# A change to a kernel

A Trainium2 kernel in raw Bass. Each change is traced through the code before it is run; then its result is given, and at the end why.

## The inputs

From the reference program:

~~~python
D_MODEL = 1024
BATCH = 1
SEQ = 1024
DEPTH = 2
N_MIXERS = 2
N_RET_LAYERS = (DEPTH + N_MIXERS - 1) // N_MIXERS
N_NA_LAYERS = DEPTH // N_MIXERS
MIX_WIDTH = D_MODEL
MEM_LEN = 256
MEM_HEADS = 4
MEM_WIDTH = D_MODEL // 4
MEM_HEAD_DIM = MEM_WIDTH // MEM_HEADS
TOK_WIDTH = MIX_WIDTH - MEM_WIDTH
RET_HEADS = 6
RET_HEAD_DIM = TOK_WIDTH // RET_HEADS
RET_CHUNK = 128
RET_ROPE_BASE = 10000.0
GN_EPS = 1e-5
NA_HEADS = 12
NA_HEAD_DIM = TOK_WIDTH // NA_HEADS
GRID_W = 64
NA_WIN_R = 8
NA_WIN_C = 16
NA_QB = 16
NA_KB = 32
FFN_HIDDEN = ((8 * D_MODEL + 3 * 256 - 1) // (3 * 256)) * 256
EPS = 1e-6
kernel_name = "hybrid_retention_natten_memory_encoder"
_drawn_inputs = setup_inputs
def setup_inputs(seed: int = 0) -> dict:
    key = jax.random.key(seed)
    ks = jax.random.split(key, 16)
    f32 = jnp.float32
    x = jax.random.normal(ks[0], (BATCH, SEQ, D_MODEL), f32)
    mem = jax.random.normal(ks[1], (BATCH, MEM_LEN, D_MODEL), f32)
    norm_g = 1.0 + 0.02 * jax.random.normal(ks[2], (DEPTH, 4, D_MODEL), f32)
    mem_norm_g = 1.0 + 0.02 * jax.random.normal(ks[3], (D_MODEL,), f32)
    mem_w_kv = jax.random.normal(ks[4], (D_MODEL, 2 * MEM_WIDTH), f32) * D_MODEL ** -0.5
    ret_w_in = jax.random.normal(ks[5], (N_RET_LAYERS, D_MODEL, 4 * TOK_WIDTH + MEM_WIDTH), f32) * D_MODEL ** -0.5
    ret_w_out = jax.random.normal(ks[6], (N_RET_LAYERS, MIX_WIDTH, D_MODEL), f32) * MIX_WIDTH ** -0.5
    ret_gn_g = 1.0 + 0.02 * jax.random.normal(ks[7], (N_RET_LAYERS, TOK_WIDTH), f32)
    ret_gn_b = 0.02 * jax.random.normal(ks[8], (N_RET_LAYERS, TOK_WIDTH), f32)
    base = jnp.log(-jnp.log(1.0 - 2.0 ** (-5.0 - jnp.arange(RET_HEADS, dtype=f32))))
    ret_decay = base[None, None, :] + 0.05 * jax.random.normal(ks[9], (N_RET_LAYERS, 2, RET_HEADS), f32)
    na_w_in = jax.random.normal(ks[10], (N_NA_LAYERS, D_MODEL, 3 * TOK_WIDTH + MEM_WIDTH), f32) * D_MODEL ** -0.5
    na_w_out = jax.random.normal(ks[11], (N_NA_LAYERS, MIX_WIDTH, D_MODEL), f32) * MIX_WIDTH ** -0.5
    na_rpb = 0.1 * jax.random.normal(ks[12], (N_NA_LAYERS, NA_HEADS, 2 * NA_WIN_R - 1, 2 * NA_WIN_C - 1), f32)
    ffn_w_in = jax.random.normal(ks[13], (DEPTH, D_MODEL, 2 * FFN_HIDDEN), f32) * D_MODEL ** -0.5
    ffn_w_out = jax.random.normal(ks[14], (DEPTH, FFN_HIDDEN, D_MODEL), f32) * FFN_HIDDEN ** -0.5
    return {"x": x, "mem": mem, "norm_g": norm_g, "mem_norm_g": mem_norm_g, "mem_w_kv": mem_w_kv,
            "ret_w_in": ret_w_in, "ret_w_out": ret_w_out, "ret_gn_g": ret_gn_g, "ret_gn_b": ret_gn_b,
            "ret_decay": ret_decay, "na_w_in": na_w_in, "na_w_out": na_w_out, "na_rpb": na_rpb,
            "ffn_w_in": ffn_w_in, "ffn_w_out": ffn_w_out}
def setup_inputs(seed=0):
    import zlib
    import numpy as np
    out = dict(_drawn_inputs(seed))
    spreads = {}
    factors = {'mem_norm_g': 8.0, 'ret_gn_g': 12.435, 'ret_gn_b': 26.221, 'na_rpb': 25.409}
    for name, (base, spread) in spreads.items():
        noise = np.random.default_rng([zlib.crc32(name.encode()), seed]).standard_normal(out[name].shape)
        drawn = base * np.exp(spread * noise) if base else spread * noise
        out[name] = __import__('jax').numpy.asarray(drawn.astype(out[name].dtype))
    for name, factor in factors.items():
        out[name] = (out[name] * factor).astype(out[name].dtype)
    return out
~~~

## The kernel

This version passes the check below. Parts that the changes do not touch are left out, as marked.

~~~python
import math
import numpy as np
from contextlib import ExitStack
import concourse.bass as bass
from concourse import mybir
P = 128
D = 1024
KD = D // P
SEQ = 1024
HALF = SEQ // 2
TT = HALF // P
MEM = 256
RH = 6
HP = 6
ROWS, GW = 16, 64
TOK_TILES = 8
WARM = 24
FIRST_LO = 6
WR, WC = 8, 16
HID = 2816
KH = HID // P
RING = 3
UW = 1024
QR, QC = 4, 16
KR = WR + QR - 1
K_ROW, K_ROWS = (0, 0, 4, 8), (WR, KR, KR, WR)
K_COL, K_COLS = (0, 8, 24, 40), (24, 32, 32, 24)
KSUM = sum(K_COLS)
COLS = (0, 3, 1, 2)
BIAS_AT = (0, 24, 48, 80)
MASK_AT = (0, 24, 48, 48)
MASKW = 80
OFFS = 12
BIASW = 40
RPB_PAD = 64
VB = HP * P // 2
U_MEM = 0
U_RET = U_MEM + 4
U_RETH = U_RET + 2
U_OUT0 = U_RETH + 4 * RH
U_NA = U_OUT0 + 2 * KD
U_V = U_NA + 2
V_K = (0, 1, 2, 3, 1, 0)
U_NAH = U_V + 2 * len(V_K)
U_OUT1 = U_NAH + 2 * HP
U_END = U_OUT1 + 2 * KD
# ... lines 47 to 53 stand in the diff
    rows, at = [], 0
    for order in (range(4), range(4 * RH + 2), 2 * list(range(KD)), range(2),
                  V_K + tuple(4 + k for k in V_K), range(2 * HP), 2 * list(range(KD))):
        rows += [at + r for r in order]
        at += max(order) + 1
    return rows
K2 = KH // 2
N_IN_FF = 7 * KH
N_OUT_FF = 7 * K2
SLOTS = 6
OP_SLOT = (1, 4, 2, 5, 0, 3)
PAIR_AT = 2
PAIR_SLOT = ((0, 3), (1, 4), (2, 5))
A_OF = {"1": 0, "2": 1, "7": 2, "3": 3, "6": 4, "5": 5, "4": 6}
FIRST_ORDER, ORDER = "76543", "1627543"
NPRE = 6
BY_TILE = 4
EARLY_IN = ((0, "1"), (1, "1"), (0, "2"), (1, "2"), (2, "1"), (2, "2"), (3, "1"), (4, "1"), (3, "2"), (5, "1"), (4, "2"), (5, "2"))
OUT_ORDER = "1765432"
def products():
    main = [(j, p) for j in range(KH) for p in (FIRST_ORDER if j < NPRE else ORDER)]
    main.remove((0, "3"))
    main.insert(main.index((1, "7")) + 1, (0, "3"))
    return list(EARLY_IN) + main
def trunk_program(nc, wpack, w1, w2, x, mem, x_cols, mem_cols, gains, gain_rows, gn, decay, rpb, ropes, decay_consts, na_masks, ident_c, out):
    F32, F32R, BF16 = mybir.dt.float32, mybir.dt.float32r, mybir.dt.bfloat16
    ACT = mybir.ActivationFunctionType
    ALU = mybir.AluOpType
    AX = mybir.AxisListType
    ROW = unit_rows()
    assert len(ROW) == U_END
    h_dram = nc.dram_tensor("h_scratch", [SEQ, D], F32).ap()
    cat_dram = nc.dram_tensor("cat_scratch", [2, KD, P, SEQ], F32).ap()
    memkv_dram = nc.dram_tensor("memkv_scratch", [P, 1024], F32).ap()
    hs_dram = nc.dram_tensor("hidden_scratch", [7, K2, P, HALF], F32).ap()
    PR = products()
    QI = {jp: q for q, jp in enumerate(PR)}
    rpb_n = 12 * 15 * 31
    vw_dram = nc.dram_tensor("value_scratch", [KSUM * ROWS, HP * P], F32)
    rpb_dram = nc.dram_tensor("rpb_scratch", [RPB_PAD + rpb_n + RPB_PAD], F32)
    KB = 1024
    base = (nc.sbuf_base + 31) // 32 * 32
    def at(name, shape, dt, off):
        return nc.alloc_sbuf_tensor_at(name, shape, dt, offset=base + off)
    stage = at("stage", [P, RING, UW], F32, 0)
    whi = at("whi", [P, RING, UW], F32R, 12 * KB)
    wlo = at("wlo", [P, RING, UW], F32R, 24 * KB)
    SM = 36 * KB
    ident = at("ident", [P, P], F32, SM)
    sumsq = at("sumsq", [P, 72], F32, SM + 512)
    msq = at("msq", [P, 72], F32, SM + 800)
    rstd = at("rstd", [P, 72], F32, SM + 1088)
    gT = at("gT", [P, 5, KD], F32, SM + 1376)
    gnT = at("gnT", [P, 2, RH], F32, SM + 1536)
    lgb = at("lgb", [P, 12], F32, SM + 1600)
    lg = at("lg", [P, 2, RH], F32, SM + 1664)
    kdec = at("kdec", [P, 2, RH], F32, SM + 1728)
    cdec = at("cdec", [P, 2, RH], F32, SM + 1792)
    negmax = at("negmax", [P, 4, 2], F32, SM + 1920)
    rowsum = at("rowsum", [P, 4, 2], F32, SM + 1952)
    rowinv = at("rowinv", [P, 4, 2], F32, SM + 1984)
    stats = at("stats", [P, 8, 6], F32, SM + 2048)
    mv = at("mv", [P, 8, 2], F32, SM + 2240)
    gvar = at("gvar", [P, 8], F32, SM + 2304)
    grstd = at("grstd", [P, 8], F32, SM + 2336)
    minus_half = at("minus_half", [P, 8], F32, SM + 2368)
    maxraw = at("maxraw", [P, 4, 2], F32, SM + 2400)
    colc = at("colc", [P, 8], F32, SM + 2528)
    kprod = at("kprod", [P, 2, RH], F32, SM + 2432)
    halfsq = at("halfsq", [P, 12], F32, SM + 2560)
    Z = SM + 3 * KB
    fac8 = at("fac8", [P, TOK_TILES], F32, SM + 2624)
    Y = at("Y", [P, TT, D], F32, Z)
    vfb = at("vfb", [P, 8, 2, P], F32, Z)
    qfb = at("qfb", [P, 2, SEQ], F32, Z)
    kTn = at("kTn", [P, 2, SEQ], F32, Z)
    OC = at("OC", [P, 2, SEQ], F32, Z + 8 * KB)
    Hb = at("Hb", [P, TT, D], F32, Z + 16 * KB)
    gB = at("gB", [P, D], F32, Z + 32 * KB)
    junk = [at("junk0", [P, D], BF16, Z + 36 * KB), at("junk1", [P, D], BF16, Z + 166 * KB)]
    X = Z + 38 * KB
# ... lines 135 to 147 left out
    u2 = at("u2", [P, HALF], F32, X + 122 * KB)
# ... lines 149 to 204 left out
    with ExitStack() as ctx:
# ... lines 206 to 246 left out
        q_sum, q_hi, q_lo, q_lo_dve, q_used = (sem(n) for n in ("q_sum", "q_hi", "q_lo", "q_lo_dve", "q_used"))
# ... lines 248 to 309 left out
        def stored(c):
            return 16 * len([b for b in range(c % 2, c + 1, 2) if b not in DIRECT])
        def unit_bank(n):
            return 2 * (n % 2)
        def banks(r):
            return 4 + r % 2, 6, 7
        def memory_scores(r):
            return PS[:, 4:6, MEM * (r % 2):MEM * (r % 2) + MEM]
        def window(t):
            rows, cols = t // 4, COLS[t % 4]
            return rows, cols, K_ROWS[rows], K_COLS[cols]
        def bias_rows(table, hp, v, first, n):
            w, at_v = K_COLS[COLS[v]], BIAS_AT[v] * (OFFS if table is TB else KR)
            return table[:, hp % 2, at_v + first * w:at_v + (first + n) * w]
        def chunks(t):
            rows, cols, n, w = window(t)
            return [(4 * cols + K_ROW[rows] // QR + c, w * min(QR, n - QR * c)) for c in range((n + QR - 1) // QR)]
        def value_unit(s, u):
            return U_V + len(V_K) * (s // 2) + (2 * (s % 2) + u)
        def value_done(s, i):
            if s % 2 and i == TT - 1:
                return USED[value_unit(s, TT - 1)]
            return v_mm, TT * s + i + 1 - s // 2
        def last_use(s, u):
            return s % 2 == 1 or u < 2
        FIRST = [(s, u, i) for s in range(4) for u in range(4) for i in range(TT)]
        FIRST += [(U_NAH + p // KD, p % KD) for p in range(2 * KD + 1)]
        def first_at(t, steps):
            cost = [VB + 32 if len(item) == 3 else HALF + 32 for item in FIRST]
            return [item for at, item in enumerate(FIRST) if sum(cost[:at]) * steps // sum(cost) == t]
        SPLIT_AT = (-3, -1, 1, 3, 6, 9, 13, 15)
        LO_AT = (-3, 0, 2, 4, 8, 10, 14, 16)
        def next_unit(T):
            return U_NAH + 2 * (T // ROWS + 1) + (T % ROWS) // KD
        def pieces_at(t, total, steps, early=0):
            left = total - early
            return range(early + left * t // steps, early + left * (t + 1) // steps) if t < steps else range(0)
        def units_done(t, total, steps, early=0):
            return [u for u in range(total // KD) if KD * u + KD - 1 in pieces_at(t, total, steps, early)]
        def steps(run):
            return run[1] + 3
        LAST = ROWS + 4
        def w_slot(n):
            return n % RING
        def w_cols(n):
            return slice(0, 2 * VB if U_V <= n < U_NAH else UW)
        def w_come(n):
            return 16 * (1 + sum(w_slot(m) == w_slot(n) for m in range(n)))
        def split_count(n):
            return n + 1 - (len(RET_BLOCKS) if n >= U_OUT0 else 0)
        def ret_op(q):
            return q // 7, RET_ORDER[q % 7]
        def ret_units(r):
            return U_RETH + 4 + 2 * r, U_RETH + 5 + 2 * r
        def ret_place(q):
            return (wop_a[:, 0, :, :], wop_b[:, 0, :, :], wop_a[:, 1, :, :], wop_b[:, 1, :, :])[q % 4]
        def ret_sum(p):
            return {"5": wsum_a[:, 0, :], "6": wsum_a[:, 1, :], "7": wsum_b[:, 0, :], "4": wsum_b[:, 1, :]}[p]
        def ret_weight(q):
            r, p = ret_op(q)
            if p in "123":
                slot = w_slot(ret_units(r)[1 if p == "3" else 0])
                return stage[:, slot, 0:HALF] if p == "1" else stage[:, slot, HALF:2 * HALF]
            return ret_sum(p)
        def ret_lo_done(q):
            r, i = q // 7, q % 7
            if RET_ORDER[i] == "5":
                return q_lo_dve, r + 1
            return q_lo, 6 * r + len([p for p in RET_ORDER[:i + 1] if p != "5"])
        def ret_tokens(p, i, k):
            if p in "124":
                return aT[:, 1 if p == "4" else 0, i, k if p == "1" else 4 + k, :]
            if i == 0:
                return {"5": aT[:, 1, 0, k, :], "3": aT[:, 1, 1, k, :], "7": sum_hi[:, 0, k, :], "6": sum_hi[:, 1, k, :]}[p]
            return {"6": sum_lo[:, 0, k, :], "3": sum_lo[:, 0, 4 + k, :], "7": sum_lo[:, 1, k, :], "5": sum_lo[:, 1, 4 + k, :]}[p]
        def ret_bank(p):
            return PS[:, 4 + RET_PLACE[p], :]
        def weight_summed(p, r):
            return q_sum, 4 * r + "5674".index(p) + 1
        SUMMED = {}
# ... lines 390 to 396 stand in the diff
            return c_sum, SUMMED[what, n]
        T0, T1 = slice(0, HALF), slice(HALF, SEQ)
        def ret_block(r, which):
            h, first = 1 + r // 2, r % 2 == 0
            if which in ("12", "22"):
                dst = kT if first else OC[:, h % 2, :]
            else:
                dst = qT[:, h % 2, :] if first else vT
            return dst[:, T0 if which[0] == "1" else T1]
        def ret_sum_at(r, which):
            if which in ("u2", "u3"):
                return ret_block(r, "12" if which == "u2" else "22")
            return ret_bank({"22": "6", "21": "4", "12": "3"}[which])
        def bank_out(p, r):
            even = r % 2 == 0
            h = 1 + r // 2
            return summed(*{"1": ("11", r), "6": ("22 out", r), "7": ("query", h) if even else ("value", h),
                            "5": ("key", h) if even else ("gate", h)}[p])
        def head_vT(h):
            return vT_first if h == 1 else vT
        RET_DONE = (q_used, 7 * 2 * (RH - 1))
        USED, count = {}, 0
        for n in range(U_END):
            if n in RET_BLOCKS:
                continue
            for l in range(2):
                at_out = n - U_OUT[l]
                if 0 <= at_out < 2 * KD and (at_out % 4 == 3 or at_out == 14):
                    USED[n] = (y_done, 16 * l + 4 * (at_out // 4) + 4)
            if n not in USED:
                count += 1
                USED[n] = (w_used, count)
        D0 = (0, 4)
        def half_sum(s, th, i):
            return (8 if s % 2 else 4 * th) + i
        def halves(s, th, i):
            return 12 * (s // 2) + half_sum(s, th, i) + 1
        W1_EARLY = [2, 0, 1, 4, 6, 8, 10]
        W1_UNITS = W1_EARLY + list(range(1, 2 * KH))
        W1_COUNT = len(W1_UNITS)
        def w1_place(u, early):
            return W1_EARLY.index(u) if u == 0 or early else len(W1_EARLY) + u - 1
        def w1_slot(m):
            return (m + 1) % RING
        def w1_come(l, m):
            return 16 * ((16, 17, 17)[w1_slot(m)] * l + m // RING + 1)
        def gated(l, j, which):
            if j < NPRE:
                return 66 * l + (QI[j, "12"[which]] + 1 if which < 2 else 2 * NPRE + j + 1)
            return 66 * l + 3 * NPRE + 3 * (j - NPRE) + which + 1
        def op_place(q):
            if q in (2, 3):
                return OPX[:, q - 2, :, :]
            return OPS[:, OP_SLOT[(q if q < 2 else q - 2) % SLOTS], :, :]
        def early_tile(j):
            return gB[:, :] if j == 5 else Hb[:, j - 1, :]
        def s1_of(j):
            return s1[:, :] if j == 0 or j >= NPRE else early_tile(j)[:, 0:HALF]
        def sg0_of(j):
            return sg0[:, :] if j == 0 or j >= NPRE else early_tile(j)[:, HALF:D]
        TW_OF = {"5": 0, "6": 1, "7": 2, "4": 3}
        def w1_of(j, p):
            return w1_place(2 * j + (1 if p == "3" else 0), j < NPRE and p in "12")
        def w1_operand(l, j, p):
            if p in TW_OF:
                return TW[:, TW_OF[p], :]
            slot = w1_slot(w1_of(j, p))
            return stage[:, slot, 0:HALF] if p == "1" else stage[:, slot, HALF:2 * HALF]
        def in_bank(l, j, p):
            here, other = (D0[l], 4 - D0[l]) if j % 2 == 0 else (4 - D0[l], D0[l])
            if j < NPRE and p in "12":
                return (4 - D0[l] + 3, 4 - D0[l] + 2, 4 - D0[l] + 1, D0[l], D0[l] + 1, D0[l] + 2)[j]
            place = {"1": 0, "2": 0, "6": 1, "7": 2, "4": 2, "5": 3, "3": 3}[p]
            return here + ((0, 2, 3, 1)[place] if j % 2 == 0 else place)
        def late_bank(l, k):
            return 4 - D0[l] + (0, 3, 2, 1)[k]
        BW_OF = {"1": 0, "5": 0, "2": 1, "7": 2, "4": 2, "6": 3, "3": 4}
        BLOCK_OF = {"1": 0, "2": 1, "3": 3}
        HT_OF = {"1": 0, "2": 1, "4": 3, "5": 4, "6": 5, "7": 6, "3": 7}
        OUT_SET = (0, 1, 0, 0, 1, 0, 1)
# ... lines 477 to 491 left out
        def _(sp):
            issued = [0]
            def load_units(upto):
                for n in range(issued[0], min(upto, U_END)):
                    if n - RING in RET_BLOCKS:
                        r, second = divmod(n - RING - RET_BLOCKS[0], 2)
                        sp.wait_ge(*ret_lo_done(7 * r + RET_ORDER.index("23"[second])))
# ... lines 499 to 581 left out
            def cat_back(l, th, tiles, free=None):
                cols = slice(HALF * th, HALF * th + HALF)
                sp.wait_ge(*(free or (USED[U_OUT[l] - 1] if l else RET_DONE)))
                for k in tiles:
                    sp.wait_ge(oc_st[k % 2], stored(8 * l + k))
                    sp.dma_start(catf[:, k, cols], cat_dram[l, k, :, cols]).then_inc(cat_ld[th][k], 16)
# ... lines 588 to 613 left out
            def store_hidden(l, j):
                g, pair = KH * l + j, K2 * l + j // 2
                for p in ("17", "24563")[j % 2]:
                    if p in "124":
                        sp.wait_ge(f_h, 2 * g + 2)
                    else:
                        sp.wait_ge(f_s, 4 * pair + 1 + "7563".index(p))
                    sp.dma_start(hs_dram[OUT_ORDER.index(p), j // 2, :, :], HT[:, HT_OF[p], :]).then_inc(f_st, 16)
# ... lines 622 to 642 left out
                    if j == NPRE + 1:
                        sp.wait_ge(f_h, 2 * (KH * l + NPRE))
                        for i in range(TT):
                            load_h(16 * l + 8 + i)
                        load_gain(2 * l + 1)
                for q in range(4):
                    load_s(l, q)
                load_w2(l, 0, 0)
                store_hidden(l, KH - 2)
                load_s(l, 4)
                load_s(l, 5)
                load_w2(l, 0, 1)
                load_s(l, 6)
                load_w2(l, 0, 2)
                load_s(l, 7)
                load_w2(l, 2, 0)
                load_s(l, 8)
                load_w2(l, 3, 0)
                store_hidden(l, KH - 1)
                for q in range(9, N_OUT_FF):
                    load_s(l, q)
                    if q in (10, 12):
                        load_w2(l, 2, q // 2 - 4)
                        load_w2(l, 3, q // 2 - 4)
                    if q in (14, 16, 18):
                        load_w2(l, 1, (q - 14) // 2)
                post(1 + 2 * l, 0)
                if l == 0:
                    load_units(U_NA + 5)
                post(1 + 2 * l, 1)
            sp.dma_start(ident[:, :], ident_c).then_inc(c_ids, 16)
            sp.dma_start(gT[:, :, :], gains).then_inc(c_ids, 16)
            load_units(2)
            for part in range(2):
                load_raw(0, part)
            load_units(3)
            load_raw(1, 0)
            load_raw(1, 1)
            load_units(4)
            load_raw(1, 2)
            load_raw(1, 3)
            load_units(5)
            sp.wait_ge(a_hi, KD)
            load_raw(2, 0)
            load_raw(2, 1)
            load_units(6)
            load_raw(2, 2)
            load_raw(2, 3)
            load_pre(0)
            load_pre(1)
            for xi in range(2, 6):
                load_pre(xi)
            load_units(7)
            for xi in range(6, 10):
                load_pre(xi)
            sp.dma_start(colc[:, :], decay_consts[:, 6 * P:6 * P + 8]).then_inc(c_ld, 16)
            sp.dma_start(lgb[:, :], decay.partition_broadcast(P)).then_inc(c_ld, 16)
            sp.dma_start(gnT[:, :, :], gn).then_inc(c_ld, 16)
            sp.wait_ge(*USED[3])
            sp.dma_start(ropeC[:, :], ropes[0, :, :]).then_inc(c_ld, 16)
            sp.dma_start(ropeS[:, :], ropes[1, :, :]).then_inc(c_ld, 16)
            sp.dma_start(rpb_dram[RPB_PAD:RPB_PAD + rpb_n], rpb).then_inc(rpb_st, 16)
            sp.wait_ge(zer, 3)
            for first in (0, RPB_PAD + rpb_n):
                sp.dma_start(bass.AP(rpb_dram, first, [[8, 8], [1, 8]]),
                             kprod[0:8, :, :].rearrange("p a c -> p (a c)")[:, 0:8]).then_inc(rpb_st, 16)
            load_units(U_RET + 5)
            sp.wait_ge(memv_rdy, 1)
            sp.wait_ge(ev_dve, 2)
            sp.dma_start(memkv_dram[:, 0:512], bdK_ret[:, :, :].rearrange("p a c -> p (a c)")).then_inc(mkv_st, 16)
            sp.dma_start(memkv_dram[:, 512:1024], memV_ret[:, :, :].rearrange("p a c -> p (a c)")).then_inc(mkv_st, 16)
            sp.wait_ge(pre_sq, 8)
            sp.wait_ge(sq_dve, 2)
            sp.dma_start(dconst[:, :, :], decay_consts[:, 0:6 * P].rearrange("p (a c) -> p a c", a=6)).then_inc(c_ids, 16)
            load_units(U_RETH + 6)
            store_cat(0)
            load_units(U_RETH + 7)
            store_cat(1)
            for h in range(1, RH):
                load_units(U_RETH + 4 * h + 6)
                if h == RH - 1:
                    load_units(U_OUT0)
                    cat_back(0, 0, range(2), (q_used, 7 * (2 * RH - 3) + 1))
                    cat_back(0, 0, range(2, KD - 2), (q_used, 7 * (2 * RH - 3) + 3))
                store_cat(h + 1)
            load_units(U_OUT0 + 5)
            cat_back(0, 1, range(KD - 2))
            for th in range(2):
                cat_back(0, th, [KD - 2])
            out_phase(0)
            ffn(0)
            def load_bias(hp):
                if hp:
                    sp.wait_ge(tb_rdy, hp)
                for g in range(2):
                    for p in range(QR):
                        first = RPB_PAD + (2 * hp + g) * 465 + 31 * (QR - 1 - p) - 8
                        src = bass.AP(rpb_dram, first, [[1, QC], [31, OFFS], [1, BIASW]])
                        for half, dst in ((g, TR), (1 - g, TRswap)):
                            at_p = GW * half + QC * p
                            sp.dma_start(dst[at_p:at_p + QC, :, :], src).then_inc(tb_ld, 16)
            sp.wait_ge(g_used, N_OUT_FF)
            sp.wait_ge(t_done, turned(6))
            sp.wait_ge(mkv_st, 32)
            sp.wait_ge(pre_sq, 26)
            sp.dma_start(bdK_na[:, :, :].rearrange("p a c -> p (a c)"), memkv_dram[:, 0:512]).then_inc(mkv_ld, 16)
            sp.dma_start(memV_na[:, :, :].rearrange("p a c -> p (a c)"), memkv_dram[:, 512:1024]).then_inc(mkv_ld, 16)
            sp.dma_start(nmask[:, :], na_masks).then_inc(mkv_ld, 16)
            sp.wait_ge(rpb_st, 48)
            load_bias(0)
            def store_values(s):
                sp.wait_ge(v_ea, 2 * s + 2)
                sp.wait_ge(v_ed, 2 * s + 2)
                for cols in range(4):
                    w = K_COLS[cols]
                    for p in range(2):
                        at_p = GW * p + K_COL[cols]
                        row = ROWS * sum(K_COLS[:cols]) + (8 * (s % 2) + p) * w
                        dst = bass.AP(vw_dram, row * HP * P + VB * (s // 2), [[HP * P, w], [2 * w * HP * P, TT], [1, VB]])
                        sp.dma_start(dst, Vs[at_p:at_p + w, s % 2, :, :]).then_inc(v_st[s % 2], 16)
            def load_values(hp):
                for b in range(2):
                    sp.wait_ge(v_st[b], 128 if hp < HP // 2 else 256)
                if hp >= 2:
                    sp.wait_ge(oc_rdy, 10 + hp - 1)
                for cols in range(4):
                    keys = QR * K_COLS[cols]
                    src = bass.AP(vw_dram, ROWS * sum(K_COLS[:cols]) * HP * P + P * hp,
                                  [[HP * P, keys], [keys * HP * P, 4], [1, P]])
                    sp.dma_start(Vc[0:keys, hp % 2, 4 * cols:4 * cols + 4, :], src).then_inc(vc_ld[hp % 2], 16)
            load_units(U_V + 8)
            store_values(0)
            load_units(U_V + 11)
            store_values(1)
            load_units(U_V + 14)
            store_values(2)
            load_values(0)
            store_cat(8)
            load_bias(1)
            load_units(U_NAH + 5)
            store_values(3)
            load_values(1)
            store_cat(9)
            for hp in range(1, HP):
                if hp == HP - 1:
                    for k in range(3):
                        cat_back(1, 0, [k], (k_last, 2 * k + 2))
                load_units(U_NAH + 2 * hp + 7)
                if hp + 1 < HP:
                    load_bias(hp + 1)
                if hp == HP - 1:
                    cat_back(1, 0, range(3, KD - 2))
                store_cat(9 + hp)
                if hp + 1 < HP:
                    load_values(hp + 1)
            load_units(U_OUT1 + 5)
            cat_back(1, 0, [KD - 2])
            cat_back(1, 1, range(KD - 1))
            load_units(U_OUT1 + 8)
            before_out(1)
            out_phase(1)
            ffn(1)
            for i in range(TT):
                sp.wait_ge(h_st[i], 16 * (N_E // TT + (i == TT - 1)))
        @block.gpsimd
        def _(pool):
            done = [0]
# ... lines 810 to 975 left out
            def weight_sum(r, p):
# ... lines 977 to 979 left out
                if p == "5":
                    pool.wait_ge(w_in[w_slot(first)], w_come(first))
                    pool.wait_ge(w_in[w_slot(second)], w_come(second))
                    pool.wait_ge(*(ret_lo_done(7 * r - 7 + RET_ORDER.index("5")) if r else USED[U_RETH + 3]))
# ... lines 984 to 992 left out
                if r:
                    pool.wait_ge(*ret_lo_done(7 * r - 7 + RET_ORDER.index(p)))
# ... lines 995 to 1093 left out
        def _(act):
# ... lines 1095 to 1100 left out
            def his(upto):
                for n in range(done[0], min(upto, U_END)):
# ... lines 1103 to 1106 left out
                    if n == U_OUT0:
                        act.wait_ge(*ret_lo_done(7 * (2 * RH - 3) + RET_ORDER.index("5")))
                        used = ret_lo_done(7 * (2 * RH - 3) + RET_ORDER.index("4"))
# ... lines 1110 to 1307 left out
            def ffn(l):
# ... lines 1309 to 1317 left out
                for q in range(N_OUT_FF):
# ... lines 1319 to 1331 left out
                    if q in (72, 73, 75, 76) and l == 0:
                        k0 = 2 * (72, 73, 75, 76).index(q)
# ... lines 1334 to 1443 left out
            def block_hi(q):
# ... lines 1445 to 1447 left out
                else:
                    act.wait_ge(q_used, q - 3)
# ... lines 1450 to 1455 left out
            def first_product(r):
                act.wait_ge(q_used, 7 * r + 1)
# ... lines 1458 to 1473 left out
            for h in range(1, RH + 1):
# ... lines 1475 to 1528 left out
                elif h == RH - 1:
                    act.wait_ge(*summed("query", h))
                    act.wait_ge(*summed("key", h))
# ... lines 1532 to 1574 left out
            for T in range(HP * ROWS + 4):
# ... lines 1576 to 1589 left out
                if t in SPLIT_AT:
                    cat_split(1, [SPLIT_AT.index(t)])
                if t in (6, 12, 17):
                    his(U_OUT1 + 4 + (6, 12, 17).index(t))
# ... lines 1594 to 1596 left out
        def _(dve):
# ... lines 1598 to 1724 left out
            def hidden_sum(l, j, p):
                g, base = KH * l + j, N_IN_FF * l
                dst, with_, after = {"6": (u2[:, :], s1_of(j), (f_ea, gated(l, j, 0))),
                                     "7": (up1[:, :], u2[:, :], (f_ed, 5 * g + 1)),
                                     "5": (up1[:, :], up1[:, :], (f_ed, 5 * g + 2)),
                                     "4": (sg1[:, :], u2[:, :], (f_ed, 5 * g + 1)),
                                     "3": (up0[:, :], u2[:, :], (f_ed, 5 * g + 1))}[p]
# ... lines 1732 to 1807 left out
            def ffn(l):
# ... lines 1809 to 1820 left out
                for j in range(1, KH):
                    for p, part in (("6", 0), ("7", 1), ("5", 2), ("4", 3), ("3", 0)):
# ... lines 1823 to 1825 left out
                        if j == KH - 1 and p in "54":
                            out_lo(l, "54".index(p))
                    if j < KH - 1:
                        hidden_part(l, j, 0)
                for q in range(N_OUT_FF):
# ... lines 1831 to 1851 left out
                    if q in (72, 73, 75, 76) and l == 0:
                        k0 = 2 * (72, 73, 75, 76).index(q)
# ... lines 1854 to 2106 left out
            def token_lo_late(k):
                dve.wait_ge(s_hi_late, 5 + k)
                dve.tensor_tensor(sum_lo[:, 0, 4 + k, :], xraw[:, 0, 4 + k, :], aT[:, 1, 1, k, :].bitcast(F32),
                                  ALU.subtract).then_inc(s_lo_four, 1)
            def first_sum_lo():
                for k in range(4):
                    dve.wait_ge(s_hi_late, k + 1)
                    dve.tensor_tensor(sum_lo[:, 1, 4 + k, :], xraw[:, 1, 4 + k, :], aT[:, 1, 0, k, :].bitcast(F32),
                                      ALU.subtract).then_inc(s_lo_one, 1)
            def product_sum(r, what):
                need, with_ = {"u2": ("6", "u2"), "u3": ("7", "u2"), "22": ("5", "u3"), "21": ("4", "u2"), "12": ("3", "u2")}[what]
                if what == "u2":
                    dve.wait_ge(c_one, r + 1)
                else:
                    dve.wait_ge(*summed(with_, r))
                dve.wait_ge(q_used, 7 * r + RET_ORDER.index(need) + 1)
                dve.tensor_tensor(ret_sum_at(r, what), ret_bank(need), ret_sum_at(r, with_), ALU.add).then_inc(c_sum, 1)
            def block_lo(r):
                q = 7 * r + RET_ORDER.index("5")
                place = ret_place(q)
                dve.wait_ge(q_hi, q + 1)
                dve.tensor_tensor(place[:, 1, :], ret_weight(q), place[:, 0, :].bitcast(F32), ALU.subtract).then_inc(q_lo_dve, 1)
            def turn_pairs(dst, bank, cols):
                dve.tensor_tensor(rtmp[0:64, :], bank[64:128, :], ropeS[64:128, cols], ALU.mult)
                link(dve.tensor_tensor(rtmp[64:128, :], bank[0:64, :], ropeS[0:64, cols], ALU.mult))
                link(dve.tensor_tensor(bank, bank, ropeC[:, cols], ALU.mult))
                return dve.tensor_tensor(dst, bank, rtmp[:, :], ALU.add)
            def query_first(r):
                dve.wait_ge(q_used, 7 * r + RET_ORDER.index("2") + 1)
                if r >= 2:
                    dve.wait_ge(qfb_rdy, r // 2)
                    dve.wait_ge(*summed("key", r // 2))
                turn_pairs(ret_block(r, "11"), ret_bank("2"), T0).then_inc(c_sum, 1)
            def key_second(r):
                dve.wait_ge(*summed("11", r))
                turn_pairs(ret_block(r, "22"), ret_sum_at(r, "22"), T1).then_inc(c_sum, 1)
            def query_second(r):
                dve.wait_ge(*summed("21", r))
                turn_pairs(ret_block(r, "21"), ret_sum_at(r, "21"), T1).then_inc(c_sum, 1)
            def key_first(r):
                dve.wait_ge(*summed("12", r))
                turn_pairs(ret_block(r, "12"), ret_sum_at(r, "12"), T0).then_inc(c_sum, 1)
            def value_first(r):
                dve.wait_ge(q_used, 7 * r + RET_ORDER.index("2") + 1)
                dve.tensor_tensor(ret_block(r, "11"), ret_bank("2"), xrow[:, T0], ALU.mult).then_inc(c_sum, 1)
            def scaled_block(r, which):
                dve.wait_ge(*summed(which, r))
                dve.tensor_tensor(ret_block(r, which), ret_sum_at(r, which), xrow[:, T0 if which == "12" else T1],
                                  ALU.mult).then_inc(c_sum, 1)
            for t in range(steps(RUN_A0) + 1):
                mem_step(RUN_A0, t)
                if t == 0:
                    scale_ropes(1)
                decays(t)
                token_sums(t)
                for ago in range(4):
                    for u in units_done(t - ago, 4 * KD, steps(RUN_A0)):
                        if u < 2:
                            rotate(U_RETH + u, (qT[:, 0, :], kT[:, :])[u], (ago,))
                        elif u == 2 and ago < 2:
                            take_scaled(U_RETH + u, vT_first, (ago,))
                        elif ago < 2:
                            take_gate(0, (ago,))
            first_sum_lo()
            for h in range(1, RH + 1):
                values(h)
                if h < RH:
                    r = 2 * h - 2
                    product_sum(r, "u2")
                    block_lo(r)
                    if h == 1:
                        for k in range(2):
                            token_lo_late(k)
                    scan(h, lambda c: product_sum(r, "u3") if c == 3 else None)
                    product_sum(r, "22")
                    query_first(r)
                    key_second(r)
                    product_sum(r, "21")
                    query_second(r)
                    product_sum(r, "12")
# ... lines 2187 to 2195 stand in the diff
                    scaled_block(r + 1, "21")
                    scaled_block(r + 1, "22")
                    product_sum(r + 1, "12")
                    scaled_block(r + 1, "12")
                    if h == RH - 1:
                        cat_split(0, range(2))
                    continue
                cat_split(0, range(2, 4))
                scan(h)
                cat_split(0, range(4, KD - 2))
                group_norm(h)
                cat_split(0, range(KD - 2, KD - 1))
                gated_values(h)
            out_phase(0)
            ffn(0)
            turn(6)
            for i in range(TT):
                dve.wait_ge(h_st[i], 64)
            def take_k(n):
                dve.wait_ge(*USED[n])
                for th in range(2):
                    ins = dve.tensor_copy(kTn[:, ((n - U_NAH) // 2) % 2, HALF * th:HALF * th + HALF],
                                          PS[:, 2 + th, :])
                ins.then_inc(ev_dve, 1)
            def take_values(s, i):
                dve.wait_ge(*value_done(s, i))
                if s >= 2:
                    dve.wait_ge(v_st[s % 2], 128 * (s // 2))
                dve.tensor_copy(Vs[:, s % 2, i, :], PS[:, i, 0:VB]).then_inc(v_ed, 1)
            for t in range(steps(RUN_A1) + 1):
                mem_step(RUN_A1, t)
                for item in first_at(t, steps(RUN_A1)):
                    if len(item) == 3 and item[1] == 3 and item[2] % 2:
                        take_values(item[0], item[2])
                    if item == (U_NAH + 1, KD - 1):
                        take_k(U_NAH + 1)
            for T in range(HP * ROWS + 4):
                q, t = T - 4, T - (HP - 1) * ROWS
                if q >= 0 and q % 4 == 3:
                    if q % ROWS == 3:
                        place[0] = output_place(10 + q // ROWS)
                    dve.wait_ge(pv, R_ROW + q + 1)
                    cols = place[0][:, (q % ROWS - 3) * GW:(q % ROWS + 1) * GW]
                    ins = dve.tensor_copy(
                        cols.rearrange("q (p g c) -> q g p c", p=QR, g=4),
                        PS[:, 7, 0:4 * GW].rearrange("q (g p c) -> q g p c", g=4, p=QR)[:, :, :, ::-1])
                    ins.then_inc(o_ev, 1)
                    if q % ROWS == ROWS - 1:
                        dve.wait_ge(o_ev, o_count(R_ROW + q + 1))
                        dve.engine_nop().then_inc(oc_rdy, 1)
                if T < HP * ROWS:
                    peak(R_ROW + T, T % ROWS, T // ROWS)
                if 0 <= T - 1 < HP * ROWS:
                    normalise(R_ROW + T - 1, False)
                if t < -2 and T % ROWS == ROWS - 2:
                    take_k(next_unit(T))
                if t in LO_AT:
                    cat_split(1, [LO_AT.index(t)])
            out_phase(1)
            ffn(1)
        @block.tensor
        def _(pe):
            def three(dst, stat, mov, start, stop, onto=False):
                pe.matmul(dst, stat[0], mov[0], start=start, stop=False, skip_group_check=onto)
                pe.matmul(dst, stat[0], mov[1], start=False, stop=False, skip_group_check=onto)
                return pe.matmul(dst, stat[1], mov[0], start=False, stop=stop, skip_group_check=onto)
            def wtile(n, k):
                c = slice(k * P, (k + 1) * P)
                return whi[:, w_slot(n), c], wlo[:, w_slot(n), c]
            def turn(t, free, part=range(KD)):
                pe.wait_ge(a_hi, a_before(t))
                pe.wait_ge(a_lo, a_before(t))
                Yt = set_tiles(t)
                pe.wait_ge(xs, tiles_before(t + 1))
                for k in part:
                    for s, v in free(k):
                        pe.wait_ge(s, v)
                    for i in range(TT):
                        ins = pe.transpose(PS[:, turn_bank(t, k), i * P:(i + 1) * P],
                                           Yt[:, i, k * P:(k + 1) * P], ident[:, :])
# ... lines 2276 to 2379 left out
            def in_product(l, q):
# ... lines 2381 to 2403 left out
                if j == 0 and p not in "12":
                    pe.wait_ge(r_lo, 5 * l + 1 + "76543".index(p))
# ... lines 2406 to 2574 left out
            def block_product(q):
# ... lines 2576 to 2579 left out
                if r % 2 == 0 and p in "16":
                    pe.wait_ge(ktok_rdy, 2 * h - 1 + "16".index(p))
                if p == "2":
                    pe.wait_ge(c_one, r + 1)
                elif p == "4":
                    pe.wait_ge(*summed("u3", r))
# ... lines 2586 to 2603 left out
                ins.then_inc(q_used, 1)
            def chunk_scores(h):
# ... lines 2606 to 2609 left out
                else:
                    pe.wait_ge(*summed("key", h - 1))
# ... lines 2612 to 2620 left out
                else:
                    pe.wait_ge(*summed("value", h - 1))
# ... lines 2623 to 2826 left out
~~~

## The check

Each version is built for the chip and then run in the instruction-level simulator with its race detector on. The run must end, and the outputs must be finite and agree with the reference within bounds. A version can fail by a data race, a semaphore race, a deadlock, NaN or inf, wrong values, a read of memory that it has not written, or a refusal by the build. The simulator fills memory that was never written with NaN and refuses most reads of bytes that still belong to an earlier tile. The race detector takes semaphore waits and drains, with what follows from them, as order. Queue order serves between TensorE's matmuls and transposes, except in the row-tile case below; on another engine it does not order a compute instruction's write after an earlier compute instruction's read, whatever the distance. It also counts as data races, when nothing orders them, two engines on one PSUM bank and 32-partition quadrant, reads included; two matmuls from different row tiles of one tiling mode into one bank and quadrant; and two Pool instructions in which different Q7 cores both read or both write the same 16 partitions, the cores being counted from each operand's start partition. A wait on an engine's compute instruction covers its earlier compute instructions. Most reads of SBUF or PSUM bytes last written under another tensor's name are refused, padding included.

## Change 1, to the kernel above

~~~diff
--- before.py
+++ after.py
@@ -47,7 +47,7 @@
 N_T = 34
 N_E = 32
 RET_BLOCKS = range(U_RETH + 4, U_OUT0)
-RET_ORDER = "1627543"
+RET_ORDER = "1672543"
 RET_PLACE = {"1": 0, "2": 0, "6": 1, "7": 2, "4": 2, "5": 3, "3": 3}
 N_RET = 14 * (RH - 1)
 def unit_rows():
@@ -390,7 +390,7 @@
         for h in range(1, RH):
             a, b = 2 * h - 2, 2 * h - 1
             for item in (("u2", a), ("u3", a), ("22", a), ("11", a), ("22 out", a), ("21", a), ("query", h), ("12", a),
-                         ("u2", b), ("11", b), ("key", h), ("u3", b), ("22", b), ("21", b), ("value", h), ("22 out", b),
+                         ("u2", b), ("key", h), ("u3", b), ("11", b), ("22", b), ("21", b), ("value", h), ("22 out", b),
                          ("12", b), ("gate", h)):
                 SUMMED[item] = len(SUMMED) + 1
         def summed(what, n):
@@ -2187,9 +2187,9 @@
                     group_norm(h)
                     product_sum(r + 1, "u2")
                     block_lo(r + 1)
-                    value_first(r + 1)
                     key_first(r)
                     product_sum(r + 1, "u3")
+                    value_first(r + 1)
                     product_sum(r + 1, "22")
                     gated_values(h)
                     product_sum(r + 1, "21")
~~~

### Trace

1. Hunks. (a) `RET_ORDER` becomes "1672543": inside each block of seven products, "7" moves to index 2 and "2" to index 3. This shifts `7 * r + RET_ORDER.index(...)` for "7" and "2", and with it what `ret_place`, `ret_op` and the q_lo counts give for these two. (b) In `SUMMED`, ("11", b) moves behind ("key", h) and ("u3", b), which alters c_sum values. (c) On VectorE, `value_first(r + 1)` moves behind `key_first(r)` and `product_sum(r + 1, "u3")`. It reads bank 4 and writes `vT`.

2. Do the c_sum numbers follow the increments? For h = 1 the a part takes 1..8: u2, u3, 22, 11, 22 out, 21, query, 12. The b part on the queue is u2 (9), `key_first` (10), u3 (11), `value_first` (12), 22 (13), 21 (14), value (15), 22 out (16), 12 (17), gate (18). The new list gives key = 10, u3 = 11 and 11 b = 12, so it agrees. Each further head adds 18, ending at 90 for h = 5.

3. PSUM banks. `RET_PLACE` puts "1" and "2" in bank 4, "6" in 5, "7" and "4" in 6, "5" and "3" in 7. "2" follows "1" in bank 4 under `pe.wait_ge(c_one, r + 1)`, so its place after "7" does not expose the read of "1". "4" reuses bank 6 under `summed("u3", r)`, and that sum waits for q_used 7r + 3, which is now the end of "7". The reuse is ordered.

4. Can the new order deadlock on the printed waits? By `bank_out`, an odd block's "7" follows `query` of the preceding even block, "5" follows `key`, and "1" follows the even block's `11`. VectorE performs `query_second(r)` before the odd block's u2, then key, u3 (needs "7"), 11 (needs "2") and 22 (needs "5"). PE supplies 7, 2, 5, and key precedes 22, so no cycle appears. The bodies of the bank-release waits in `block_product` are left out.

5. Operand slots. For r = 0, q = 2 is now "7" in `wop_a[:, 1]` and q = 3 is "2" in `wop_b[:, 1]`. ScalarE's `act.wait_ge(q_used, q - 3)` guards slot q % 4 by position: q = 4 waits for 1, q = 37 for 34, q = 69 for 66. The rule does not care which product sits there. `ret_lo_done` gives "7" 6r + 3 and "2" 6r + 4; "5" stays at r + 1 of q_lo_dve. Pool's interleaving of sums and remainders is left out.

6. Stage release. SyncE waits on `"23"[second]` by index, so a block's first unit goes free at q_lo 6r + 4 rather than 6r + 3. That is later, hence no early overwrite. Pool's sum "5" needs the next units, and its place in the queue is not printed.

7. Which waits name a position by a plain number? `first_product` uses 7r + 1, still "1". `RET_DONE` is 70, all products. There remain the two loads for h = RH - 1 = 5: `cat_back(0, 0, range(2), (q_used, 7 * (2 * RH - 3) + 1))` and `cat_back(0, 0, range(2, KD - 2), (q_used, 7 * (2 * RH - 3) + 3))`. The last block is r = 9, so the values are 64 and 66.

8. What did 64 and 66 stand for? Formerly 64 meant "1" was finished and 66 meant "1", "6" and "2" were. Now 66 means "1", "6" and "7"; "2" ends at 67. `ret_tokens` has "1" read `aT[:, 0, i, k, :]` and "2" read `aT[:, 0, i, 4 + k, :]`, while "6" and "7" read only sum tensors. At 2 KiB per k, the hi tiles 0..3 span 8 KiB and the hi tiles 4..7 the next 8 KiB. A `catf` tile of SEQ fp32 is 4 KiB, so tiles 0 and 1 fill 8 KiB and tiles 2 and 3 the next 8 KiB. The two-stage wait fits `catf` lying over `aT[:, 0]`: tiles 2 and 3 hit "2"'s hi operand. The two allocations are left out, so the overlap is inferred from these guards.

9. Does another wait cover product "2" of block 9? `oc_st` with `stored(k)` for k = 2, 3 concerns earlier head stores. The `load_units` calls before it wait at most on unit U_OUT0 - 2, the first unit of r = 9, by q_lo 58 and q_sum 40. Neither reaches q_used 67. The DMA can therefore be issued once "7" ends, while the matmuls of "2" still read `aT`; only a semaphore wait would order them.

10. Weighing. The sum counters, banks and release indices follow the permutation. The literal `+ 3` does not: the load of cat tiles 2 and 3 loses its order against the last block's "2". The first failure forecast is an unordered DMA write against a PE read; finite wrong values or a refused read under another name would only be its consequence. A Pool-side deadlock remains possible in unseen lines and ranks below.

Verdict before the run: it fails with a data race (chance of passing: 10 in 100).

### Result

The version failed with a data race.

~~~text
RaceCondition: Single-core race (core 0)
WRITE(catf_85) without proper synchronization with prior op READ(aT_84) which is PE instruction #1687, but this WRITE is only synchronized with PE instructions through #1676. The current op is SDMA packets on HWDGE queue of SP (qSPDynamicHW) engines 0,1,2,3,4,5,6,7,8,9,10,11,12,13,14,15 (#73 on engine 0).
Prior Instruction I-15210 :  PE Matmult out=[dt.float32@PS_set+2048:[[4096, 128], [1, 512]]] in=[dt.float32r@aT_84_set+2048:[[16384, 128], [1, 512]], dt.float32r@wop_a_139_set+1536:[[2048, 128], [1, 128]]] start_tensor_calc=False stop_tensor_calc=False tile_size=(128, 128) tile_position=(0, 0) 
Current Instruction I-299 :  SP DMACopy wait:S[oc_st0]>=32 out=[dt.float32@catf_85_set+2048:[[8192, 128], [1, 512]]] in=[dt.float32@cat_scratch_set+262144:[[1024, 128], [1, 512]]] queue=qSPDynamicHW mode=Copy oob_is_err=True cce_op=AluOpType.bypass single_packet=False ant_dge_precooked=True  update:S[cat_ld0_2]+=16
~~~

## Trying a fix

Step 8 found this: `catf_85` offset 2048 is cat tile 2, and `aT_84` offset 2048 is hi tile 4, read by "2" in Matmult I-15210. I-299 waits only through PE #1676, short of #1687. The repair must wait for "2" itself, at 67, wherever `RET_ORDER` places it.

~~~diff
--- before.py
+++ after.py
@@ -724,5 +724,5 @@
                     load_units(U_OUT0)
                     cat_back(0, 0, range(2), (q_used, 7 * (2 * RH - 3) + 1))
-                    cat_back(0, 0, range(2, KD - 2), (q_used, 7 * (2 * RH - 3) + 3))
+                    cat_back(0, 0, range(2, KD - 2), (q_used, 7 * (2 * RH - 3) + RET_ORDER.index("2") + 1))
                 store_cat(h + 1)
             load_units(U_OUT0 + 5)
~~~

The wait becomes 63 + 3 + 1 = 67, so tiles 2 to 5 are loaded only after "2" has read `aT`. The load of tiles 0 and 1 stays at 64, the end of "1", still first. The units of block 9 are issued before this wait, and VectorE first needs the cat tiles after its last block sum, so a deadlock looks unlikely. A second fault in unprinted lines remains possible. Chance of passing: 86 in 100.

The patched version passed the check.

The run confirms that 67 ends the race and that the new order passes in the simulator; the patched version was not run on a chip. The patch cures the fault and keeps every hunk of the change. As before the change, these loads wait for "2". The plain `+ 1` in the load of tiles 0 and 1 and in `first_product` still holds only while "1" comes first, so a permutation that moves "1" would need those mended.

## Why change 1 failed

The deciding rule, from the check and the code, is that a DMA write over bytes that PE reads needs a semaphore wait, or an order that follows from one, that covers the last of those reads. Before the change "162" opened each block, so a count of 66 included product "2" and the plain `+ 3` protected the tokens. The Trainium skill's overview page calls unsynchronised concurrent access to the same memory a real hazard, so a chip could feed overwritten tokens to "2"; how often the timing permits it was not run.

The trace in hindsight. Steps 7 to 9 decided it and hold: 66 is a literal position, "2" ends at 67, and the `load_units` calls before the loads wait at most on q_lo and q_sum for the first unit of r = 9, not on q_used 67. Step 8 inferred the overlap of `catf` and `aT` from the guards because the allocations are left out; the message confirms it. The doubts of steps 4, 5, 6 and 10 about bank-release waits and Pool's queue rested on left-out lines. The patched version keeps the new order and passes, which settles them for the simulator: neither a deadlock nor a second race appears there.

To carry over. When instructions that raise one semaphore are reordered, recount which reads each wait on it still covers, first the waits that name a position by a plain number. Here the guard of a load that overwrites an operand had to follow "2", the last reader of those tiles, rather than the third place.
